# A change to a kernel

A Trainium2 kernel in raw Bass. Each change is traced through the code before it is run; then its result is given, and at the end why.

## The inputs

From the reference program:

~~~python
D_MODEL = 1024
BATCH = 1
SEQ = 512
DEPTH = 1
N_META = 16
BLOCK_Q = 128
EPS = 1e-6
NEG_INF = -1e30
SSM_WIDTH = D_MODEL // 2
SSM_GROUP = 16
SSM_GROUPS = SSM_WIDTH // SSM_GROUP
SSM_STATE = 64
DT_MIN = 1e-3
DT_MAX = 1e-1
ATT_HEADS = 4
QK_DIM = 64
V_DIM = 2 * QK_DIM
ATT_WIDTH = ATT_HEADS * V_DIM
QK_COLS = ATT_HEADS * 2 * QK_DIM
IN_COLS = SSM_WIDTH + 2 * QK_COLS + ATT_WIDTH + 2 * D_MODEL
SPLITS = (SSM_WIDTH,
          SSM_WIDTH + QK_COLS,
          SSM_WIDTH + 2 * QK_COLS,
          SSM_WIDTH + 2 * QK_COLS + ATT_WIDTH,
          SSM_WIDTH + 2 * QK_COLS + ATT_WIDTH + D_MODEL)
D_FF = ((8 * D_MODEL // 3 + 127) // 128) * 128
CONV_W = 3
DEPTH_2 = 2
CHUNK = 64
D_MIX = D_MODEL
GROUP_W = D_MIX // 4
NORM_EPS = 1e-6
MASK_VALUE = -1e30
GATE_FLOOR = 1e-20
A_KERNEL = 31
B_HEADS = 4
B_DK = GROUP_W // B_HEADS
B_DV = GROUP_W // B_HEADS
C_HEADS = 4
C_HEADDIM = GROUP_W // C_HEADS
C_GROUPS = 2
C_STATE = 128
C_CONV = 4
D_HEADS = 4
D_Q_RANK = 256
def setup_inputs(seed=0):
    out = dict(first_inputs(seed))
    for name, value in second_inputs(seed + 1).items():
        if name != "x":
            out[name + "_2"] = value
    return out
def setup_inputs(seed=0):
    import zlib
    import numpy as np
    out = dict(_drawn_inputs(seed))
    spreads = {}
    factors = {'ssm_a_re': 8.0,
     'ssm_a_im': 2.803,
     'ssm_log_dt': 2.808,
     'ssm_b_re': 3.942,
     'ssm_b_im': 3.935,
     'ssm_c_re': 3.981,
     'ssm_c_im': 3.941,
     'ssm_glu_b': 8.0,
     'q_norm_g': 4.218,
     'k_norm_g': 4.335,
     'subln_g': 3.981,
     'conv_b': 6.959,
     'post_norm_g_2': 3.042,
     'a_dw_b_2': 4.817,
     'a_ln_g_2': 8.0,
     'a_ln_b_2': 8.0,
     'a_pw_b_2': 5.95,
     'b_norm_g_2': 6.365,
     'c_norm_g_2': 3.848,
     'd_qa_g_2': 8.0,
     'd_kva_g_2': 8.0}
    for name, (base, spread) in spreads.items():
        noise = np.random.default_rng([zlib.crc32(name.encode()), seed]).standard_normal(out[name].shape)
        drawn = base * np.exp(spread * noise) if base else spread * noise
        out[name] = jnp.asarray(drawn.astype(out[name].dtype))
    for name, factor in factors.items():
        out[name] = (out[name] * factor).astype(out[name].dtype)
    return out
~~~

## The kernel

This version passes the check below. Parts that the changes do not touch are left out, as marked.

~~~python
from contextlib import ExitStack
import numpy as np
import concourse.bass as bass
from concourse import mybir
F32 = mybir.dt.float32
I32 = mybir.dt.int32
ACT = mybir.ActivationFunctionType
ALU = mybir.AluOpType
AX = mybir.AxisListType
P = 128
D = 1024
KD = D // P
NMETA = 16
SEQ = 512
T = SEQ + NMETA
H = T // 2
WSLOTS = 4
EPS = 1e-6
NFF = 22
FF0 = 12 + 4 + 16 + 2 + 8 + 8
# ... lines 21 to 34 left out
VEC2 = [("pre", 8), ("post", 8), ("dww", 2 * (TAPS + 1)), ("dwb", 2), ("lng", 2), ("lnb", 2), ("pwb", 2), ("lbl", 4),
        ("bng", 2), ("ccw", 24), ("ccb", 6), ("dtb", 1), ("alog", 1), ("dsk", 2), ("cng", 2), ("qag", 2), ("kvg", 1), ("isl", 1)]
CONSTS = [("ident", P), ("ones", P), ("pair64", P), ("mult", 28), ("lvl", 256), ("dist", T), ("mlamask", SEQ), ("causal", P),
# ... lines 38 to 47 left out
PHASE1 = ["u0", "u1", "u2", "u3", "q0", "q1", "nq0", "q2", "nq1", "q3", "nq2", "k0", "nq3", "tr0", "tr1", "tr2", "tr3",
# ... lines 49 to 56 left out
SWQ, SWR, SWK, SWV, SWP = 0, 768, 1024, 1280, 1536
WO = 4
UP1 = WO + NFF
def product_order():
    order = [(0, x) for x in (0, 3, 1, 2, 4, 5, 6)] + [(1, x) for x in range(7)]
    order += [(i, x) for i in (2, 3) for x in (0, 1, 2, 5, 6)] + [(2, 3), ("n", 0), (2, 4), (3, 3), (3, 4)]
    order += [(4, 0), (5, 0), ("n", 1), (4, 1), (5, 1)] + [(i, x) for i in (4, 5) for x in (4, 3, 2, 5, 6)]
    return order + [(i, x) for i in range(6, UP1 + 4) for x in range(7)]
def numbered(keys):
# ... lines 66 to 75 stand in the diff
    def __call__(self, name, add=1):
        self.base[name] = self.base.get(name, 0) + add
        return self.now(name)
    def now(self, name):
        return self.sems[name], self.base.get(name, 0)
def build(nc, a, out):
    with ExitStack() as ctx:
        def sb(name, shape, dt=F32):
            return ctx.enter_context(nc.sbuf_tensor(name, shape, dt))
        SEMS = {}
# ... lines 86 to 89 left out
        for b in range(8):
            sem(f"ba{b}")
# ... lines 92 to 100 left out
        for k in range(WSLOTS):
            sem(f"w_ready{k}")
            sem(f"w_free{k}")
        for name in ("par_in", "cst_in", "sc_far", "g_full", "ones_in", "eps_ready", "v_zero", "v_ready", "v_part", "o_turned", "v_fold", "s5_dt", "ys_gelu",
                     "out_done", "dve_step", "act_step", "pool_step", "sq_ready", "rms_root", "hn_ready", "s5_x", "s5_ph",
# ... lines 106 to 113 left out
        ring = sb("ring", [P, WSLOTS, 1024])
        X = sb("X", [P, KD, T])
        HN = sb("HN", [P, KD, T])
        R = sb("R", [P, T])
# ... lines 118 to 122 left out
        def c(name, lo=0, n=None, rows=P):
            s, e = CC[name]
            return cst[0:rows, s + lo:e if n is None else s + lo + n]
# ... lines 126 to 147 left out
        SS = cut(2 * 4 * (NB4 + 1), 2, 4, NB4 + 1)
# ... lines 149 to 151 left out
        COS = sb("COS", [P, SEQ])
        SIN = sb("SIN", [P, SEQ])
# ... lines 154 to 175 left out
        epsc = sb("epsc", [P, 4])
# ... lines 177 to 187 left out
        SA = cut(2 * 4 * 512, 2, 4, 512)
# ... lines 189 to 191 left out
        UU = cut(2 * 257, 2, 257)
# ... lines 193 to 195 left out
        UW = cut(4 * 257, 4, 257)
# ... lines 197 to 201 left out
        KH = NFF // 2
# ... lines 203 to 213 left out
        XK = X[:, :, NMETA:T]
        SW = V[:].rearrange("p a b -> p (a b)")[:, 0:NSW]
        PAR2 = V[:].rearrange("p a b -> p (a b)")[:, NSW:NSW + LAYERS * NV2].rearrange("p (l c) -> p l c", l=LAYERS)
        def v2(l, name, k=0, m=1, rows=P):
            s_ = V2[name][0] + k
            return PAR2[0:rows, l, s_:s_ + m]
# ... lines 220 to 272 left out
        HF = [slice(0, 256), slice(256, 512)]
        def bank(b):
            return PS[b // 2][:, b % 2, :]
# ... lines 276 to 283 left out
        def _(sp):
            n = Tally("sp", sp, SEMS)
            head = 3 * P + 28
            sp.dma_start(cst[:, 0:head], a["cst"][:, 0:head]).then_inc(SEMS["ones_in"], 16)
# ... lines 288 to 291 left out
            def load(k):
                if k >= WSLOTS:
                    sp.wait_ge(*n(f"w_free{k % WSLOTS}"))
                sp.dma_start(ring[:, k % WSLOTS, :], w[k]).then_inc(SEMS[f"w_ready{k % WSLOTS}"], 16)
# ... lines 296 to 300 left out
            sp.dma_start(cst[:, head:], a["cst"][:, head:]).then_inc(SEMS["cst_in"], 16)
# ... lines 302 to 309 left out
            for h, q in enumerate(HF):
                for t in range(KD):
                    sp.wait_ge(SEMS["x2"], (LAYERS - 1) * 2 * KD + h * KD + t + 1)
                    sp.dma_start(out[t][:, q], XK[:, t, q]).then_inc(SEMS["out_done"], 16)
            sp.wait_ge(SEMS["out_done"], 2 * 16 * KD)
        @block.tensor
        def _(pe):
# ... lines 317 to 320 left out
            def put(p, counted=True):
                pe.wait_ge(*n.now(f"free{p}"))
                if counted:
                    n.base[f"free{p}"] = n.base.get(f"free{p}", 0) + 1
            def slot(k):
                pe.wait_ge(*n(f"w_ready{k}", 16))
            def freed(ins, k):
                ins.then_inc(SEMS[f"w_free{k}"], 1)
            def norm_sum():
                put(0, False)
                for k in (0, 1, 2, 3, KD - 1):
                    if k < 4:
                        pe.wait_ge(*n("sq_ready"))
                    else:
                        pe.wait_ge(*n("sq_sum"))
# ... lines 336 to 420 left out
            over = {(0, 1): 3, (4, 1): 0, (4, 2): 1, (KD - 1, 2): 2}
# ... lines 422 to 452 left out
            def gate_half(k, h):
                if h == 0:
                    slot(k % 4)
                pe.wait_ge(*n.now(f"g_free{h}"))
# ... lines 457 to 534 left out
            for h in range(2):
                pe.wait_ge(*n.now(f"g_free{h}"))
# ... lines 537 to 578 left out
            def bank_free(at):
# ... lines 580 to 588 left out
                elif old[1] in (0, 3):
                    pe.wait_ge(SEMS["snap"], KEPT[old])
                else:
                    pe.wait_ge(SEMS["ff_u"], READ[old])
            half = [slice(14 + 257 * h, 271 + 257 * h) for h in range(2)]
            def product(i, x):
                at = AT[i, x]
                k = FF0 + 2 * (i - WO)
                sa, sv, s_ = k % WSLOTS, (k + 1) % WSLOTS, SA[:, i % 2]
                left = (ring[:, sa, 0:512], ring[:, sa, 512:1024], s_[:, 1], s_[:, 0], s_[:, 3], s_[:, 2], ring[:, sv, 512:1024])[x]
                rows = PJ[:, 12:20, :] if i < WO else HN[:, :, :]
                lo, hi = ([rows[:, r:r + 4, q] for q in half] for r in (0, 4))
# ... lines 601 to 610 left out
                over = []
                if at == 0:
                    over = [(FF0 - 2 * WO - 1) % WSLOTS]
                elif ORDER[at - 1][1] == 6:
                    k0 = FF0 + 2 * (ORDER[at - 1][0] - WO)
                    over = [(k0 + 1) % WSLOTS, k0 % WSLOTS]
                bank_free(at)
                for b in range(4):
                    if i == WO and x in (0, 1, 4):
                        pe.wait_ge(SEMS["hn_ready"], hn0 + {0: 1, 1: 5, 4: 9}[x] + b)
                    ins = mm(PS[at % 8 // 2][:, at % 2, 0:257], left[:, b * P:b * P + P], right[:, b, :], start=(b == 0), stop=(b == 3))
                    if over:
                        freed(ins, over.pop(0))
                ins.then_inc(SEMS["ff_p"], 1)
            def half_sum(h):
                at = AT["n", h]
                bank_free(at)
                pe.wait_ge(*n("sq_sum"))
                pe.wait_ge(SEMS["sq_ready"], n.base["sq_ready"] - (4 if h == 0 else 0))
                for k in range(6 - h, KD):
                    ins = mm(PS[at % 8 // 2][:, at % 2, 0:257], c("ones"), HN[:, k, half[h]], start=(k == 6 - h), stop=(k == KD - 1))
# ... lines 632 to 643 left out
            product(3, 4)
            product(4, 0)
            product(5, 0)
            half_sum(1)
            product(4, 1)
            product(5, 1)
            for i in (4, 5):
                for x in (4, 3, 2, 5, 6):
                    product(i, x)
# ... lines 653 to 669 stand in the diff
                            if steps[q][0] != m:
                                continue
                            b, w0 = steps[q][1], q * P
                            left = (ring[:, sa, w0:w0 + P], ring[:, sa, 512 + w0:512 + w0 + P], SA[:, j % 2, 1, w0:w0 + P],
                                    SA[:, j % 2, 0, w0:w0 + P], SA[:, j % 2, 3, w0:w0 + P], SA[:, j % 2, 2, w0:w0 + P],
                                    ring[:, sv, 512 + w0:512 + w0 + P])[x]
                            right = (hid[:, b, 0:256], hid[:, KH + b, 0:256], hid_t(1, b, 1)[:, 0], hid_t(0, b, 1)[:, 0],
                                     hid[:, KH + b, 256:512], hid_t(2, b, 1)[:, 0], hid_t(3, b, 1)[:, 0])[x]
                            at = AT[UP1 + m, x]
                            if b == 0:
                                bank_free(at)
                            ins = mm(PS[at % 8 // 2][:, at % 2, 0:256], left, right, start=(b == 0), stop=(b == KH - 1))
                            if b == KH - 1:
# ... lines 683 to 690 stand in the diff
                    pe.wait_ge(s, uses)
# ... lines 692 to 708 stand in the diff
                        slot(r)
                        take(b)
                    for i in range(lo, hi):
                        if j == 0:
                            chunk_in(i)
                        ins = mm(bank(b), ring[:, r, i * P:i * P + P], HN[:, i, 0:SEQ], start=(i == 0), stop=(i == KD - 1))
                        if i == 0 or (i == 1 and j == 0 and l == 0):
                            freed(ins, (r - 1 - i) % WSLOTS)
                    if hi == KD:
                        ins.then_inc(SEMS[f"ba{b}"], 1)
                def half(i):
                    part(10 + i // 2, 4 * (i % 2), 4 * (i % 2) + 4)
                def d_sums():
                    pe.wait_ge(*n("d_tok"))
                    take(2)
                    for b in range(2):
                        ins = mm(bank(2), c("ones"), SQD[:, b, :], start=(b == 0), stop=(b == 1))
                    ins.then_inc(SEMS["ba2"], 1)
                    take(3)
                    mm(bank(3), c("ones"), SQD[:, 2, :], start=True, stop=True).then_inc(SEMS["ba3"], 1)
                def d_query(h):
                    x = (6, 7, 2, 3)[h]
                    take(x)
# ... lines 732 to 734 left out
                    ins.then_inc(SEMS[f"ba{x}"], 1)
                def d_swapped():
                    take(5)
# ... lines 738 to 740 left out
                def d_keys(g):
                    for x in range(2):
                        take(4 + 2 * g + x)
                    for x in range(2):
                        b, hk = 4 + 2 * g + x, SWK + (2 * g + x) * 64
                        mm(bank(b)[64 * x:64 * x + 64], SW[:, hk:hk + 64], CK, start=True, stop=True).then_inc(SEMS[f"ba{b}"], 1)
                def d_values():
                    for x in range(2):
# ... lines 749 to 752 left out
                        ins.then_inc(SEMS[f"ba{2 + x}"], 1)
# ... lines 754 to 784 left out
                def b_level(i):
# ... lines 786 to 788 left out
                    for x in range(8):
                        cc, t = x // 4, x % 4
                        for hh in range(2):
# ... lines 792 to 795 left out
                            if x == 7:
                                ins.then_inc(SEMS[f"bd{6 + hh}" if i < 4 else f"ba{6 + hh}"], 1)
                def b_values():
                    pe.wait_ge(*n("b_tok"))
                    for x in range(2):
# ... lines 801 to 804 left out
                        ins.then_inc(SEMS[f"ba{6 + x}"], 1)
                def b_keys():
                    pe.wait_ge(*n("b_mul"))
                    for x in range(2):
# ... lines 809 to 812 left out
                        ins.then_inc(SEMS[f"ba{6 + x}"], 1)
# ... lines 814 to 841 left out
                def b_sums():
                    pe.wait_ge(*n("b_tok"))
                    for cc in range(2):
                        take(4 + cc)
                        mm(bank(4 + cc), c("pair64"), SQB[:, cc, :], start=True, stop=True).then_inc(SEMS[f"ba{4 + cc}"], 1)
# ... lines 847 to 866 left out
                def c_decay():
                    pe.wait_ge(*n("c_mul"))
                    for h in range(4):
                        take(2 + h)
                        mm(bank(2 + h), c("sel4", h * P, P, 4), AC4[0:4, :], start=True, stop=True).then_inc(SEMS[f"ba{2 + h}"], 1)
# ... lines 872 to 892 left out
                def c_states():
                    pe.wait_ge(*n("c_mul"))
                    pe.wait_ge(*n("c_tok"))
                    for x in range(2):
                        take(2 + x)
# ... lines 898 to 902 left out
                def c_out():
                    pe.wait_ge(*n("c_mul", 2))
                    pe.wait_ge(*n("c_cme"))
                    take(6)
                    take(7)
                    for e in range(2):
                        pair = [(g, 2 * g + (g + e) % 2, slice(64 * ((g + e) % 2), 64 * ((g + e) % 2) + 64)) for g in range(2)]
                        for t in range(4):
                            ts_ = slice(t * P, t * P + P)
                            for g, h, rows in pair:
                                ins = mm(bank(6 + g)[rows, ts_], XDT[:, t, h, :], DD[:, h, ts_], start=True, stop=(t == 0))
                            if t == 0:
                                continue
                            for g, h, rows in pair:
                                ins = mm(bank(6 + g)[rows, ts_], HS[:, t - 1, h * 64:h * 64 + 64], EAB[:, h, ts_], start=False, stop=True)
                                if t == 3 and e:
                                    ins.then_inc(SEMS[f"bd{6 + g}"], 1)
                def c_sums():
                    pe.wait_ge(*n("c_tok"))
# ... lines 922 to 933 stand in the diff
                pe.wait_ge(*n("small_in", 16))
                pe.wait_ge(*n("d_mul"))
                d_swapped()
                d_query(0)
                d_query(1)
                part(6)
                d_query(2)
                d_query(3)
                part(7)
# ... lines 943 to 945 left out
                part(8)
                part(9)
                pe.wait_ge(*n("d_tok"))
                pe.wait_ge(*n("d_q"))
                s, uses = n.now("bf4")
# ... lines 951 to 1028 left out
                for i in range(4):
                    j = NPROJ + i
                    slot(j % WSLOTS)
                    take(j % 2)
                    for x, src in enumerate((24, 25, 26, 27, 20, 21, 22, 23)):
# ... lines 1034 to 1036 left out
                        ins = mm(bank(j % 2), ring[:, j % WSLOTS, b * P:b * P + P], PJ2[:, src, :], start=(x == 0), stop=(x == KD - 1))
                        if x == 0:
                            freed(ins, (j - 1) % WSLOTS)
                    ins.then_inc(SEMS[f"ba{j % 2}"], 1)
                def tail(i, h, lo=0, hi=KD):
                    j = NPROJ + i
                    if lo == 0:
                        if h == 0:
                            slot(j % WSLOTS)
                        take(j % 2)
                    for x, src in enumerate((24, 25, 26, 27, 20, 21, 22, 23)):
                        if not lo <= x < hi:
                            continue
                        b = src - 20
# ... lines 1051 to 1069 stand in the diff
                def post_sum(h):
                    take(2)
                    pe.wait_ge(*n("y_sum"))
                    mm(bank(2)[:, 0:256], c("ones"), PJ2[:, KD - 2, HF[h]], start=True, stop=False)
                    pe.wait_ge(*n("y_sq", KD if h == 0 else 4))
                    mm(bank(2)[:, 0:256], c("ones"), PJ2[:, KD - 1, HF[h]], start=False, stop=True).then_inc(SEMS["ba2"], 1)
                def pre_sum(h):
                    take(3)
                    for k in range(KD):
                        pe.wait_ge(*n("sq_ready"))
                        ins = mm(bank(3)[:, 0:256], c("ones"), HN[:, k, HF[h]], start=(k == 0), stop=(k == KD - 1))
                    ins.then_inc(SEMS["ba3"], 1)
# ... lines 1082 to 1091 left out
                if l + 1 < LAYERS:
                    head(0, 0, 0, 4)
                    post_sum(1)
                    head(0, 0, 4, KD)
                    head(1, 0)
                    head(2, 0)
                    pre_sum(1)
                    head(3, 0)
# ... lines 1100 to 1102 left out
        def _(act):
            n = Tally("act", act, SEMS)
            af = nc.scalar.activation
            def step(ins):
                ins.then_inc(SEMS["act_step"], 1)
                act.wait_ge(*n("act_step"))
            def mark(name):
                act.drain().then_inc(SEMS[name], 1)
            act.wait_ge(SEMS["eps_ready"], 1)
            def log_exp():
                nc.scalar.preload_act_table_set("natural_log_exp_and_others")
            def norm(src, ready, nb=2, width=H):
                log_exp()
                for k in range(KD):
                    ready(k)
                    af(HN[:, k, 0:nb * width], src[:, k, :], ACT.Square).then_inc(SEMS["sq_ready"], 1)
                root(nb, width)
            def root(nb=2, width=H):
                act.wait_ge(*n("act_full0"))
                step(af(R[:, 0:nb * width].rearrange("p (a b) -> p a b", a=nb), PS[0][:, 0:nb, 0:width], ACT.Ln,
                        bias=epsc[:, 0:1], scale=1.0 / D))
                af(R[:, 0:nb * width], R[:, 0:nb * width], ACT.Exp, scale=-0.5).then_inc(SEMS["rms_root"], 1)
            log_exp()
            act.wait_ge(SEMS["par_in"], 16)
            af(s5c[:, 0, :], par1[:, V1["ldt"][0]:V1["ldt"][1]], ACT.Exp).then_inc(SEMS["s5_dt"], 1)
            for k in range(KD):
                act.wait_ge(SEMS[f"x_in{k}"], 16)
                af(HN[:, k, :], X[:, k, :], ACT.Square).then_inc(SEMS["sq_ready"], 1)
# ... lines 1131 to 1136 left out
            step(act.drain())
# ... lines 1138 to 1145 left out
            def square(dst):
                step(act.drain())
                af(R[:, :], PJ[:, dst, :], ACT.Square).then_inc(SEMS["qk_sq"], 1)
            def sqroot(name, j):
                p = BANK[name]
                act.wait_ge(*n(f"act_full{p}"))
                af(two(RT[:, j, :]), halves(p), ACT.Ln, bias=epsc[:, 0:1], scale=1.0 / 64).then_inc(SEMS[f"free{p}"], 1)
                step(act.drain())
                af(RT[:, j, :], RT[:, j, :], ACT.Exp, scale=-0.5).then_inc(SEMS["qk_root"], 1)
# ... lines 1155 to 1165 left out
            step(act.drain())
# ... lines 1167 to 1235 left out
            for k in range(2):
                act.wait_ge(*n(f"act_full{k}"))
                af(two(PJ[:, 12 + k, :]), halves(k), ACT.Tanh, scale=0.5).then_inc(SEMS[f"free{k}"], 1)
            act.wait_ge(*n("qk_n"))
            step(act.drain())
            af(PJ[:, 0:4, :], PJ[:, 0:4, :], ACT.Gelu_apprx_tanh).then_inc(SEMS["ys_gelu"], 1)
            def gate(k, h):
                act.wait_ge(*n("g_full"))
                af(PJ[:, 12 + k, h * H:h * H + H], PS[h][:, 1, 0:H], ACT.Tanh, scale=0.5).then_inc(SEMS[f"g_free{h}"], 1)
# ... lines 1245 to 1258 left out
            def weighed(h, t):
# ... lines 1260 to 1263 left out
                af(OR[0:rows, h * 5 + t, :], PS[1][0:rows, 0, 0:P], ACT.Copy, scale=rs).then_inc(SEMS["free1"], 1)
# ... lines 1265 to 1298 left out
            step(act.drain())
            step(af(st[:, OS:OS + 5 * HEADS], st[:, OS:OS + 5 * HEADS], ACT.Ln, bias=epsc[:, 0:1], scale=1.0 / P))
            af(st[:, OS:OS + 5 * HEADS], st[:, OS:OS + 5 * HEADS], ACT.Exp, scale=-0.5).then_inc(SEMS["o_root"], 1)
            gate(15, 1)
            for m in range(4):
                act.wait_ge(*n(f"act_full{m}"))
                af(two(TH[:, m, :]), halves(m), ACT.Tanh, scale=0.5, bias=glub2[:, m:m + 1]).then_inc(SEMS["glu_th"], 1)
            for h in range(HEADS):
                act.wait_ge(*n(f"act_full{h}"))
                af(PJ[:, h + 4, 0:NMETA], ps(h)[:, 0:NMETA], ACT.Copy, scale=lamc[:, 6:7])
                af(PJ[:, h + 4, NMETA:T], ps(h)[:, P:P + SEQ], ACT.Copy, scale=lamc[:, 6:7]).then_inc(SEMS[f"free{h}"], 1)
# ... lines 1310 to 1312 left out
            def square(k, q):
                act.wait_ge(*n("h_ready"))
                af(HN[:, k, q], X[:, k, q], ACT.Square).then_inc(SEMS["sq_ready"], 1)
            def half_rms(h):
                b, q = AT["n", h] % 8, half[h]
                act.wait_ge(*n("act_full0"))
                af(R[:, q], PS[b // 2][:, b % 2, 0:257], ACT.Ln, bias=epsc[:, 0:1], scale=1.0 / D).then_inc(SEMS["n_read"], 1)
                step(act.drain())
                af(R[:, q], R[:, q], ACT.Exp, scale=-0.5).then_inc(SEMS["rms_root"], 1)
# ... lines 1322 to 1324 left out
            def kept(i, x):
                at = AT[i, x]
                act.wait_ge(SEMS["ff_p"], DONE[i, x])
                af(SN[:, i % 2, x // 3], PS[at % 8 // 2][:, at % 2, 0:257], ACT.Copy, scale=0.5 if i < WO else 1.0)\
                    .then_inc(SEMS["snap"], 1)
# ... lines 1330 to 1340 left out
            kept(3, 0)
# ... lines 1342 to 1344 left out
            kept(2, 3)
# ... lines 1346 to 1348 left out
            kept(3, 3)
            square(7, half[1])
            square(6, half[1])
            kept(4, 0)
            kept(5, 0)
            half_rms(1)
            nc.scalar.preload_act_table_set("gelu_apprx_tanh_and_others")
            kept(4, 3)
            gelu()
            kept(5, 3)
            for i in range(6, UP1):
                kept(i, 0)
                gelu()
                kept(i, 3)
            gelu()
            act.wait_ge(*n("d_trig_arg"))
            af(COS[:, :], COS[:, :], ACT.Sin)
            af(SIN[:, :], SIN[:, :], ACT.Sin).then_inc(SEMS["d_trig"], 1)
            kept(UP1, 0)
            kept(UP1, 3)
            def full(b):
                act.wait_ge(*n(f"ba{b}"))
# ... lines 1371 to 1389 stand in the diff
                def head(j, q, w=256):
                    full(j % 2)
                    o = bank(j % 2)[:, 0:w]
                    if j < 3:
                        af(SQD[:, j, q], o, ACT.Square)
                        released(af(PJ2[:, (18, 19, 17)[j], q], o, ACT.Copy), j % 2)
                    else:
                        af(PJ2[:, 16, q], o, ACT.Copy)
                        released(af(KRR[rr, q], o[96:128], ACT.Copy), 1)
                def evac_gate(j, dst, x):
                    full(j % 2)
                    af(GT[x // 2][:, x % 2, :], bank(j % 2), ACT.Tanh, scale=0.5)
                    released(af(PJ2[:, dst, :], bank(j % 2), ACT.Copy), j % 2)
                def swapped():
                    full(5)
                    for h in range(HEADS):
                        ins = af(QR[rr, h, :], bank(5)[32 * h:32 * h + 32], ACT.Copy, scale=-(QKR ** -0.5))
                    released(ins, 5)
                def query(h):
                    x = (6, 7, 2, 3)[h]
                    full(x)
                    released(af(QF[0:QKR, h, :], bank(x)[0:QKR], ACT.Copy, scale=-(QKR ** -0.5)), x)
                    mark("d_qe")
                def d_exps(t):
                    act.wait_ge(*n("d_sc"))
                    x = SD[:, t, 0:t * P + P]
                    af(x, x, ACT.Exp, bias=sd[:, t:t + 1], scale=-1.0, accum_out=sd[:, 4 + t:5 + t])
# ... lines 1417 to 1421 left out
                def b_rect(i):
                    m = 1 << i
                    act.wait_ge(SEMS["b_zero"], 1)
                    full(6)
                    full(7)
                    for b in range(P // (2 * m)):
                        r0 = 2 * m * b
                        ins = af(BS[r0:r0 + m, :, :, r0 + m:r0 + 2 * m],
                                 PS[3][r0:r0 + m].rearrange("p h (x q) -> p h x q", x=8)[:, :, :, m * b:m * b + m], ACT.Copy)
                    released(ins, 6)
                    mark("bf7")
                    mark("b_act")
# ... lines 1434 to 1444 stand in the diff
                full(2)
                released(af(RD[:, 0, :], bank(2), ACT.Ln, bias=epsc[:, 0:1], scale=1.0 / 256), 2)
                full(3)
                released(af(RD[:, 1, :], bank(3), ACT.Ln, bias=epsc[:, 0:1], scale=1.0 / P), 3)
                step(act.drain())
                af(RD[:, :, :], RD[:, :, :], ACT.Exp, scale=-0.5).then_inc(SEMS["d_root"], 1)
                evac(4, 6)
                evac(5, 8, ACT.Tanh)
                mark("a_act")
                act.wait_ge(*n("c_dve"))
                step(af(R[0:4, 0:SEQ], R[0:4, 0:SEQ], ACT.Exp, scale=-1.0))
                af(LB2[0:4, 0:1], v2(l, "alog", rows=4), ACT.Exp)
                af(R[0:4, 0:SEQ], R[0:4, 0:SEQ], ACT.Ln, bias=epsc[0:4, 2:3]).then_inc(SEMS["c_act"], 1)
# ... lines 1458 to 1461 left out
                af(LB[:, 4:6], LB[:, 4:6], ACT.Tanh, scale=0.5).then_inc(SEMS["b_act"], 1)
# ... lines 1463 to 1467 left out
                for g in range(2):
                    for x in range(2):
                        b = 4 + 2 * g + x
                        full(b)
                        released(af(KF[0:64, 2 * g + x, :], bank(b)[64 * x:64 * x + 64], ACT.Copy), b)
                for x in range(2):
                    full(2 + x)
                    released(af(VD[:, 2 * x:2 * x + 2, :].rearrange("p a b -> p (a b)"), bank(2 + x), ACT.Copy), 2 + x)
# ... lines 1476 to 1481 left out
                for h in range(HEADS):
# ... lines 1483 to 1493 left out
                    if h == 2:
                        act.wait_ge(*n("a_dve"))
                        af(SQA[:, :, :], CA[:, :, :], ACT.Square).then_inc(SEMS["a_sq"], 1)
# ... lines 1497 to 1509 left out
                    if h == 2:
# ... lines 1511 to 1513 left out
                        step(act.drain())
                        af(RA, RA, ACT.Exp, scale=-0.5).then_inc(SEMS["a_act"], 1)
# ... lines 1516 to 1536 left out
                    if h == 2:
                        c_tanh(1)
                        act.wait_ge(*n("a_dve"))
                        af(SQA[:, :, :], CA[:, :, :], ACT.Tanh, scale=0.5).then_inc(SEMS["a_act"], 1)
# ... lines 1541 to 1563 left out
                af(WCOL[:, :, :], WCOL[:, :, :], ACT.Exp).then_inc(SEMS["c_act"], 1)
# ... lines 1565 to 1567 left out
                af(DD[:, :, :], DD[:, :, :], ACT.Exp).then_inc(SEMS["c_act"], 1)
                act.wait_ge(*n("b_dve"))
                af(SQB[:, :, :], ACC[:, :, :], ACT.Square).then_inc(SEMS["b_tok"], 1)
# ... lines 1571 to 1576 left out
                step(act.drain())
                af(RB[:, :, :], RB[:, :, :], ACT.Exp, scale=-0.5).then_inc(SEMS["b_act"], 1)
# ... lines 1579 to 1584 left out
                af(SQC[:, :, :], YC[:, :, :], ACT.Square).then_inc(SEMS["c_tok"], 1)
# ... lines 1586 to 1588 left out
                step(act.drain())
                af(RC[:, :, :], RC[:, :, :], ACT.Exp, scale=-0.5).then_inc(SEMS["c_act"], 1)
# ... lines 1591 to 1593 left out
                def evac_y(i, q, w=256):
                    full(i % 2)
                    af(PJ2[:, i, q], bank(i % 2)[:, 0:w], ACT.Square).then_inc(SEMS["y_sq"], 1)
                    released(af(HNY[:, i, q], bank(i % 2)[:, 0:w], ACT.Copy), i % 2)
                def half_root(b, q):
                    full(b)
                    released(af(R[:, q], bank(b)[:, 0:256], ACT.Ln, bias=epsc[:, 0:1], scale=1.0 / D), b)
                    step(act.drain())
                    af(R[:, q], R[:, q], ACT.Exp, scale=-0.5).then_inc(SEMS["rms_root"], 1)
                def squares(k0, q):
                    for k in range(k0, k0 + 4):
                        act.wait_ge(*n("x2"))
                        af(HN[:, k, q], XK[:, k, q], ACT.Square).then_inc(SEMS["sq_ready"], 1)
# ... lines 1607 to 1632 left out
        def _(pool):
            n = Tally("pool", pool, SEMS)
            tt = nc.gpsimd.tensor_tensor
            def step(ins):
                ins.then_inc(SEMS["pool_step"], 1)
                pool.wait_ge(*n("pool_step"))
# ... lines 1639 to 1670 left out
            for l in range(LAYERS):
                if l == 0:
                    pool.wait_ge(SEMS["o_norm"], 1)
                    pool.dma_start(PAR2[:, :, :], a["par2"]).then_inc(SEMS["par2_in"], 16)
# ... lines 1675 to 1698 left out
        def _(dve):
# ... lines 1700 to 1702 left out
            def link(ins):
                ins.then_inc(SEMS["dve_step"], 1)
                dve.wait_ge(*n("dve_step"))
            def mark(name):
                dve.drain().then_inc(SEMS[name], 1)
            def post(name):
                dve.sem_inc(SEMS[name], 1)
            def join():
                link(dve.drain())
# ... lines 1712 to 1717 left out
            def norm(x, gain, width, t0=0):
                dve.wait_ge(*n("rms_root"))
                for k in range(KD):
                    stt(HN[:, k, 0:width], x[:, k, :], gain(k), R[:, 0:width], ALU.mult, ALU.mult).then_inc(SEMS["hn_ready"], 1)
# ... lines 1722 to 1753 left out
            for k in range(5, KD):
                dve.wait_ge(SEMS["sq_ready"], k + 1)
# ... lines 1756 to 1760 left out
            sa, ca, ka = SIN[:, 0:448], COS[:, 0:448], T2[:, 0, 0:448]
# ... lines 1762 to 1820 left out
            for a_ in range(4):
# ... lines 1822 to 1825 left out
                s0, s1 = (SS[:, r, :, 1:NB4 + 1] for r in range(2))
# ... lines 1827 to 1908 left out
            def sums(i):
                k = FF0 + 2 * (i - WO)
                sa, sv = k % WSLOTS, (k + 1) % WSLOTS
                for k_ in (k, k + 1):
                    dve.wait_ge(SEMS[f"w_ready{k_ % WSLOTS}"], 16 * (k_ // WSLOTS + 1))
                a11, a12 = ring[:, sa, 0:512], ring[:, sa, 512:1024]
                a21, a22 = ring[:, sv, 0:512], ring[:, sv, 512:1024]
                s1, s2, s3, s4 = (SA[:, i % 2, x] for x in range(4))
# ... lines 1917 to 1949 left out
            def part(i, x, w=257):
                at = AT[i, x]
                dve.wait_ge(SEMS["ff_p"], DONE[i, x])
                return PS[at % 8 // 2][:, at % 2, 0:w]
            def kept(i, x, w=257):
                dve.wait_ge(SEMS["snap"], KEPT[i, x])
                return SN[:, i % 2, x // 3, 0:w]
            def kept_sums(i):
                return UW[:, 2 * (i % 2)], UW[:, 2 * (i % 2) + 1]
            def out_first(i):
                x0, (u2, _) = X[:, 2 * i, half[0]], kept_sums(i)
                s1 = kept(i, 0)
                link(tt(x0, x0, s1, ALU.add))
                stt(x0, part(i, 1), 0.5, x0, ALU.mult, ALU.add).then_inc(SEMS["ff_u"], 1)
                if i > 1:
                    mark("h_ready")
                stt(u2, part(i, 2), 0.5, s1, ALU.mult, ALU.add).then_inc(SEMS["ff_u"], 1)
                join()
            def out_over(i):
# ... lines 1969 to 1971 left out
                stt(x0, part(i, 4), 0.5, x0, ALU.mult, ALU.add).then_inc(SEMS["ff_u"], 1)
                mark("h_ready")
            def out_lower(i):
                x1, (u2, u3) = X[:, 2 * i + 1, half[0]], kept_sums(i)
                stt(u3, part(i, 5), 0.5, u2, ALU.mult, ALU.add).then_inc(SEMS["ff_u"], 1)
                join()
                link(tt(x1, x1, u3, ALU.add))
                stt(x1, part(i, 6), 0.5, x1, ALU.mult, ALU.add).then_inc(SEMS["ff_u"], 1)
# ... lines 1980 to 1986 left out
            def squares_added(k, q, value):
                dve.wait_ge(SEMS["sq_ready"], KD + value)
                link(tt(HN[:, k, q], HN[:, k, q], HN[:, k - 1, q], ALU.add))
            def half_norm2(h, k0):
                for k in range(k0, k0 + 4):
                    stt(HN[:, k, half[h]], X[:, k, half[h]], v1("g2", k), R[:, half[h]], ALU.mult, ALU.mult)\
                        .then_inc(SEMS["hn_ready"], 1)
# ... lines 1994 to 2019 left out
            dve.wait_ge(*n("rms_root"))
# ... lines 2021 to 2028 left out
            dve.wait_ge(*n("rms_root"))
# ... lines 2030 to 2047 left out
            lo, hi = quarters(HN[:, :, :])
# ... lines 2049 to 2052 left out
            for j in range(NFF):
# ... lines 2054 to 2056 left out
                s1, u2, u3 = kept(i, 0), UU[:, 0], UU[:, 1]
                tt(FA[:, 0:257], s1, part(i, 1), ALU.add).then_inc(SEMS["ff_u"], 1)
                tt(u2, s1, part(i, 2), ALU.add).then_inc(SEMS["ff_u"], 1)
                join()
                s5 = kept(i, 3)
                link(tt(u3, u2, s5, ALU.add))
                tt(FA[:, 257:514], u3, part(i, 4), ALU.add).then_inc(SEMS["ff_u"], 1)
# ... lines 2064 to 2070 left out
                tt(u3, u2, part(i, 5), ALU.add).then_inc(SEMS["ff_u"], 1)
                join()
                link(tt(BV[:, 255:512], u3, s5, ALU.add))
                tt(BV[:, 0:255], u3[:, 2:257], part(i, 6)[:, 2:257], ALU.add).then_inc(SEMS["ff_u"], 1)
# ... lines 2075 to 2095 left out
            post("d_trig_arg")
            dve.wait_ge(*n("d_trig"))
            link(ts(SIN[:, :], SIN[:, :], c("sgn"), None, ALU.mult))
            def total(m):
                i = UP1 + m
                u2, u3 = UU[:, 0, 0:256], UU[:, 1, 0:256]
                x0, x1 = X[:, 2 * m, NMETA:T], X[:, 2 * m + 1, NMETA:T]
                s1 = kept(i, 0, 256)
                link(tt(x0[:, 0:256], x0[:, 0:256], s1, ALU.add))
                tt(x0[:, 0:256], x0[:, 0:256], part(i, 1, 256), ALU.add).then_inc(SEMS["ff_u"], 1)
                tt(u2, s1, part(i, 2, 256), ALU.add).then_inc(SEMS["ff_u"], 1)
                join()
                s5 = kept(i, 3, 256)
                link(tt(u3, u2, s5, ALU.add))
                link(tt(x0[:, 256:512], x0[:, 256:512], u3, ALU.add))
                tt(x0[:, 256:512], x0[:, 256:512], part(i, 4, 256), ALU.add).then_inc(SEMS["ff_u"], 1)
                mark("x1_ready")
                tt(u3, u2, part(i, 5, 256), ALU.add).then_inc(SEMS["ff_u"], 1)
                link(tt(x1[:, 256:512], x1[:, 256:512], s5, ALU.add))
                tt(x1[:, 0:256], x1[:, 0:256], u3, ALU.add)
                link(tt(x1[:, 256:512], x1[:, 256:512], u3, ALU.add))
                tt(x1[:, 0:256], x1[:, 0:256], part(i, 6, 256), ALU.add).then_inc(SEMS["ff_u"], 1)
# ... lines 2118 to 2142 stand in the diff
                ts(CWH[:, 24:30], v2(l, "ccb", 0, 6), 0.5, None, ALU.mult)
                v.memset(HP[:, :, 0:30], 0.0)
                dve.wait_ge(*n("d_misc"))
                link(ts(DT4, PJ2[0:4, 16, :], v2(l, "dtb", rows=4), None, ALU.add))
                stt(R[0:4, 0:SEQ], DT4, -1.0, DT4, ALU.mult, ALU.max).then_inc(SEMS["c_dve"], 1)
                dve.wait_ge(*n("d_root"))
                for b in range(2):
                    stt(CQ[:, b, :], CQ[:, b, :], v2(l, "qag", b), RD[:, 0, :], ALU.mult, ALU.mult)
                stt(CK, CK, v2(l, "kvg"), RD[:, 1, :], ALU.mult, ALU.mult).then_inc(SEMS["d_mul"], 1)
                dve.wait_ge(*n("c_act"))
                link(stt(DT4, DT4, 0.0, R[0:4, 0:SEQ], ALU.max, ALU.add))
# ... lines 2154 to 2156 left out
                def taps(cc, lo, hi):
                    for tap in range(lo, hi):
                        x, w1 = HP[:, cc, tap:tap + SEQ], DWH[:, 32 * cc + tap:32 * cc + tap + 1]
                        if tap == 0:
                            link(ts(CA[:, cc, :], x, w1, v2(l, "dwb", cc), ALU.mult, ALU.add))
# ... lines 2162 to 2166 left out
                def scores(t):
                    w_ = t * P + P
                    got(2 + t % 2)
                    released(v.tensor_tensor_reduce(SD[:, t, 0:w_], bank(2 + t % 2)[:, 0:w_], c("mlamask", SEQ - w_, w_), 1.0, 3.0e38,
# ... lines 2171 to 2279 left out
                def xs(m):
# ... lines 2281 to 2450 left out
                def residual(q):
                    dve.wait_ge(*n("rms_root"))
                    for k in range(KD):
                        link(stt(PJ2[:, 8 + k, q], HNY[:, k, q], v2(l, "post", k), R[:, q], ALU.mult, ALU.mult))
                        tt(XK[:, k, q], XK[:, k, q], PJ2[:, 8 + k, q], ALU.add).then_inc(SEMS["x2"], 1)
                def half_norm(q):
                    dve.wait_ge(*n("rms_root"))
                    for k in range(KD):
                        stt(HN[:, k, q], XK[:, k, q], v2(l + 1, "pre", k), R[:, q], ALU.mult, ALU.mult).then_inc(SEMS["hn_ready"], 1)
# ... lines 2460 to 2486 left out
def layout(x):
# ... lines 2488 to 2502 left out
    down = f["w_down"][0].reshape(2, NFF // 2, P, 4, 2, P).transpose(3, 1, 4, 2, 0, 5).reshape(NFF // 2, 4, 2, P, 2, P)
# ... lines 2504 to 2601 left out
~~~

## The check

Each version is built for the chip and then run in the instruction-level simulator with its race detector on. The run must end, and the outputs must be finite and agree with the reference within bounds. A version can fail by a data race, a semaphore race, a deadlock, NaN or inf, wrong values, a read of memory that it has not written, or a refusal by the build. The simulator fills memory that was never written with NaN and refuses most reads of bytes that still belong to an earlier tile.

## Change 1, to the kernel above

~~~diff
--- before.py
+++ after.py
@@ -66,10 +66,11 @@
     return {key: k + 1 for k, key in enumerate(keys)}
 ORDER = product_order()
 AT = {key: k for k, key in enumerate(ORDER)}
-DONE = numbered(key for key in ORDER if key[0] != "n")
+LAST = UP1 + 3
+DONE = numbered([key for key in ORDER if key[0] not in ("n", LAST)] + [(LAST, x) for x in (0, 1, 2, 5, 6, 3, 4)])
 KEPT = numbered(key for key in ORDER if key[0] != "n" and key[1] in (0, 3))
 READ = numbered([(i, x) for i in (0, 1) for x in (1, 2, 4, 5, 6)] + [(i, x) for i in (2, 3) for x in (1, 2, 5, 6)]
-                + [(2, 4), (3, 4)] + [(i, x) for i in range(4, UP1 + 4) for x in (1, 2, 4, 5, 6)])
+                + [(2, 4), (3, 4)] + [(i, x) for i in range(4, LAST) for x in (1, 2, 4, 5, 6)] + [(LAST, x) for x in (1, 2, 5, 6, 4)])
 class Tally:
     def __init__(self, who, eng, sems):
         self.who, self.eng, self.sems, self.base = who, eng, sems, {}
@@ -653,17 +654,20 @@
             for i in range(6, UP1):
                 for x in range(7):
                     product(i, x)
-            for g in range(KH):
+            def down(g, xs):
                 j = NFF + g
                 sa, sv = (FF0 + 2 * j) % WSLOTS, (FF0 + 2 * j + 1) % WSLOTS
-                slot(sa)
-                slot(sv)
+                if xs[0] == 0:
+                    slot(sa)
+                    slot(sv)
                 if g < 3:
                     pe.wait_ge(*n("dt_ready"))
                 steps = [divmod(4 * g + q, KH) for q in range(4)]
-                over = [(sa - 1) % WSLOTS, (sa - 2) % WSLOTS]
+                over = [(sa - 1) % WSLOTS, (sa - 2) % WSLOTS] if xs[0] == 0 else []
+                if xs == (3,) and g == KH - 2:
+                    over = [(FF0 + 2 * (NFF + KH) - 1 - y) % WSLOTS for y in range(2)]
                 for m in sorted({m for m, _ in steps}):
-                    for x in range(7):
+                    for x in xs:
                         if x == 2 and m == steps[0][0]:
                             pe.wait_ge(*n("sa_ready"))
                         for q in range(4):
@@ -683,8 +687,10 @@
                                 ins.then_inc(SEMS["ff_p"], 1)
                             elif over:
                                 freed(ins, over.pop(0))
-            pe.wait_ge(SEMS["ff_u"], len(READ))
-            pe.wait_ge(SEMS["snap"], len(KEPT))
+            for g in range(KH - 2):
+                down(g, tuple(range(7)))
+            for g in (KH - 2, KH - 1):
+                down(g, (0, 1, 2, 5, 6))
             def take(b):
                 s, uses = n.now(f"bf{b}")
                 if uses:
@@ -692,17 +698,6 @@
                 n(f"bf{b}")
             turned = [0]
             for l in range(LAYERS):
-                if l == 0:
-                    take(0)
-                    for k in range(5, KD):
-                        if k == 5:
-                            pe.wait_ge(*n("sq_sum"))
-                            n("sq_ready", 6)
-                        else:
-                            pe.wait_ge(*n("sq_ready"))
-                        ins = mm(bank(0), c("ones"), HN[:, k, 0:SEQ], start=(k == 5), stop=(k == KD - 1))
-                    ins.then_inc(SEMS["ba0"], 1)
-                    n("hn_ready", KD)
                 def part(j, lo=0, hi=KD):
                     r, b = j % WSLOTS, j % 2
                     if lo == 0:
@@ -922,12 +917,43 @@
                     for g in range(2):
                         take(4 + g)
                         mm(bank(4 + g), c("ones"), SQC[:, g, :], start=True, stop=True).then_inc(SEMS[f"ba{4 + g}"], 1)
+                def head(j, h, lo=0, hi=KD, first=False):
+                    if lo == 0:
+                        if h == 0:
+                            slot(j)
+                        take(j % 2)
+                    for x in range(lo, hi):
+                        if j == 0:
+                            pe.wait_ge(*n("hn_ready"))
+                        ins = mm(bank(j % 2)[:, 0:256], ring[:, j, x * P:x * P + P], HN[:, x, HF[h]], start=(x == 0), stop=(x == KD - 1))
+                        if x == 0 and (j == 0) == (h == 0) and not first:
+                            freed(ins, (j - 1) % WSLOTS)
+                    if hi == KD:
+                        ins.then_inc(SEMS[f"ba{j % 2}"], 1)
+                def first_sum(h):
+                    take(3)
+                    pe.wait_ge(*n("sq_sum") if h == 0 else n.now("sq_sum"))
+                    for k in range(5, KD):
+                        if k > 5:
+                            pe.wait_ge(SEMS["sq_ready"], n.base["sq_ready"] + 8 + 2 * h)
+                        ins = mm(bank(3)[:, 0:256], c("ones"), HN[:, k, HF[h]], start=(k == 5), stop=(k == KD - 1))
+                    ins.then_inc(SEMS["ba3"], 1)
                 if l == 0:
-                    for j in range(4):
-                        part(j)
-                else:
-                    for j in range(4):
-                        head(j, 1)
+                    for g in (KH - 2, KH - 1):
+                        down(g, (3,))
+                    pe.wait_ge(SEMS["ff_u"], READ[LAST, 6])
+                    first_sum(0)
+                    for g in (KH - 2, KH - 1):
+                        down(g, (4,))
+                    pe.wait_ge(SEMS["snap"], len(KEPT))
+                    head(0, 0, first=True)
+                    first_sum(1)
+                    n("sq_ready", 10)
+                    pe.wait_ge(SEMS["ff_u"], len(READ))
+                    for j in (1, 2, 3):
+                        head(j, 0)
+                for j in range(4):
+                    head(j, 1)
                 d_sums()
                 part(4)
                 part(5)
@@ -1051,19 +1077,6 @@
                         ins = mm(bank(j % 2)[:, 0:256], ring[:, j % WSLOTS, b * P:b * P + P], PJ2[:, src, HF[h]],
                                  start=(x == 0), stop=(x == KD - 1))
                         if x == 0 and (i == 4) == (h == 0):
-                            freed(ins, (j - 1) % WSLOTS)
-                    if hi == KD:
-                        ins.then_inc(SEMS[f"ba{j % 2}"], 1)
-                def head(j, h, lo=0, hi=KD):
-                    if lo == 0:
-                        if h == 0:
-                            slot(j)
-                        take(j % 2)
-                    for x in range(lo, hi):
-                        if j == 0:
-                            pe.wait_ge(*n("hn_ready"))
-                        ins = mm(bank(j % 2)[:, 0:256], ring[:, j, x * P:x * P + P], HN[:, x, HF[h]], start=(x == 0), stop=(x == KD - 1))
-                        if x == 0 and (j == 0) == (h == 0):
                             freed(ins, (j - 1) % WSLOTS)
                     if hi == KD:
                         ins.then_inc(SEMS[f"ba{j % 2}"], 1)
@@ -1371,19 +1384,6 @@
             def released(ins, b):
                 ins.then_inc(SEMS[f"bf{b}"], 1)
             for l in range(LAYERS):
-                if l == 0:
-                    log_exp()
-                    for k in range(KD):
-                        if k % 2 == 0 and k:
-                            kept(UP1 + k // 2, 0)
-                            kept(UP1 + k // 2, 3)
-                        act.wait_ge(SEMS["x1_ready"], k + 1)
-                        af(HN[:, k, 0:SEQ], XK[:, k, :], ACT.Square).then_inc(SEMS["sq_ready"], 1)
-                    full(0)
-                    ins = af(R[:, 0:SEQ], bank(0), ACT.Ln, bias=epsc[:, 0:1], scale=1.0 / D)
-                    released(ins, 0)
-                    step(act.drain())
-                    af(R[:, 0:SEQ], R[:, 0:SEQ], ACT.Exp, scale=-0.5).then_inc(SEMS["rms_root"], 1)
                 def evac(j, dst, func=ACT.Copy):
                     full(j % 2)
                     released(af(PJ2[:, dst, :], bank(j % 2), func, scale=1.0 if func == ACT.Copy else 0.5), j % 2)
@@ -1434,11 +1434,34 @@
                 def c_tanh(m):
                     act.wait_ge(*n("c_dve"))
                     af(PJ2[:, 10 + m, :], CX[:, m % 3, :], ACT.Tanh).then_inc(SEMS["c_th"], 1)
+                def first_square(k, q):
+                    act.wait_ge(*n("x1_ready"))
+                    af(HN[:, k, q], XK[:, k, q], ACT.Square).then_inc(SEMS["sq_ready"], 1)
+                def first_root(q):
+                    full(3)
+                    released(af(R[:, q], bank(3)[:, 0:256], ACT.Ln, bias=epsc[:, 0:1], scale=1.0 / D), 3)
+                    step(act.drain())
+                    af(R[:, q], R[:, q], ACT.Exp, scale=-0.5).then_inc(SEMS["rms_root"], 1)
+                if l == 0:
+                    log_exp()
+                    for k in range(6):
+                        if k % 2 == 0 and k:
+                            kept(UP1 + k // 2, 0)
+                            kept(UP1 + k // 2, 3)
+                        first_square(k, slice(0, SEQ))
+                    kept(LAST, 0)
+                    first_square(6, HF[0])
+                    first_square(7, HF[0])
+                    kept(LAST, 3)
+                    first_root(HF[0])
+                    first_square(7, HF[1])
+                    first_square(6, HF[1])
+                    head(0, HF[0])
+                    first_root(HF[1])
+                    for j in (1, 2, 3):
+                        head(j, HF[0])
                 for j in range(4):
-                    if l == 0:
-                        head(j, slice(0, SEQ), SEQ)
-                    else:
-                        head(j, HF[1])
+                    head(j, HF[1])
                     if j == 2:
                         mark("d_tok")
                 mark("d_misc")
@@ -2118,25 +2141,48 @@
                 mark("x1_ready")
             n.base["sq_ready"] = KD + 12
             sums(UP1 + 2)
-            for m in range(4):
+            for m in range(3):
                 total(m)
                 for g in range(3 * m + 3, min(3 * m + 6, KH)):
                     sums(UP1 + g)
-                if m == 3:
-                    break
                 for k in range(2 * m, 2 * m + 2):
                     dve.wait_ge(*n("sq_ready"))
                     if k:
                         link(tt(HN[:, k, 0:SEQ], HN[:, k, 0:SEQ], HN[:, k - 1, 0:SEQ], ALU.add))
             post("sq_sum")
+            def first_norm(q):
+                dve.wait_ge(*n("rms_root"))
+                for k in range(KD):
+                    stt(HN[:, k, q], XK[:, k, q], v2(0, "pre", k), R[:, q], ALU.mult, ALU.mult).then_inc(SEMS["hn_ready"], 1)
+            u2, u3, u4 = UU[:, 0, 0:256], UU[:, 1, 0:256], UW[:, 0, 0:256]
+            x0, x1 = XK[:, 6, :], XK[:, 7, :]
+            s1 = kept(LAST, 0, 256)
+            link(tt(x0[:, HF[0]], x0[:, HF[0]], s1, ALU.add))
+            tt(x0[:, HF[0]], x0[:, HF[0]], part(LAST, 1, 256), ALU.add).then_inc(SEMS["ff_u"], 1)
+            mark("x1_ready")
+            tt(u2, s1, part(LAST, 2, 256), ALU.add).then_inc(SEMS["ff_u"], 1)
+            join()
+            tt(u3, u2, part(LAST, 5, 256), ALU.add).then_inc(SEMS["ff_u"], 1)
+            join()
+            link(tt(x1[:, HF[0]], x1[:, HF[0]], u3, ALU.add))
+            tt(x1[:, HF[0]], x1[:, HF[0]], part(LAST, 6, 256), ALU.add).then_inc(SEMS["ff_u"], 1)
+            mark("x1_ready")
+            s5 = kept(LAST, 3, 256)
+            tt(u4, u2, s5, ALU.add)
+            link(tt(u3, u3, s5, ALU.add))
+            link(tt(x1[:, HF[1]], x1[:, HF[1]], u3, ALU.add))
+            post("x1_ready")
+            link(tt(x0[:, HF[1]], x0[:, HF[1]], u4, ALU.add))
+            dve.wait_ge(SEMS["par2_in"], 16)
+            first_norm(HF[0])
+            tt(x0[:, HF[1]], x0[:, HF[1]], part(LAST, 4, 256), ALU.add).then_inc(SEMS["ff_u"], 1)
+            mark("x1_ready")
+            first_norm(HF[1])
             def got(b):
                 dve.wait_ge(*n(f"bd{b}"))
             def released(ins, b):
                 ins.then_inc(SEMS[f"bf{b}"], 1)
-            dve.wait_ge(SEMS["par2_in"], 16)
             for l in range(LAYERS):
-                if l == 0:
-                    norm(XK, lambda k: v2(l, "pre", k), SEQ)
                 tt(LB[:, 4:6], v2(l, "lbl", 2, 2), v2(l, "lbl", 0, 2), ALU.subtract).then_inc(SEMS["b_dve"], 1)
                 ts(DWH[:, :], v2(l, "dww", 0, 64), 0.5, None, ALU.mult)
                 ts(CWH[:, 0:24], v2(l, "ccw", 0, 24), 0.5, None, ALU.mult)
~~~

### Trace

1. Hunks.
 - Tables: `DONE` and `READ` renumber `LAST` = 29.
 - PE: `down(g, xs)` splits g = 9 and 10. The full wait on `ff_u`/`snap` is dropped. The full-width sum and `part(0..3)` go; `first_sum` (bank 3) and half-width `head` (banks 0, 1) come in.
 - DVE: `total(3)` is written out, with `u4` in `UW` and two `first_norm` calls.
 - Semaphores: `ff_p`, `ff_u`, `snap`, `x1_ready`, `sq_ready`, `rms_root`, `hn_ready`, `ba*`, `bf*`, `w_free*`.

2. Banks. `ORDER` holds 14+10+5+5+10 = 44 entries before i = 6, so `LAST` starts at 44+23*7 = 205. Banks for x = 0..6 are 5, 6, 7, 0, 1, 2, 3. Row m = 3 covers blocks 33..43: g = 8 does b = 0..2, g = 9 does 3..6, g = 10 does 7..10. Thus `start` and `bank_free` for every x of `LAST` stay in g = 8, which still runs all seven. Are open groups in banks 0 and 1 harmed by `first_sum(0)` starting in bank 3? The Trainium skill's PSUM page says a first matmul clears bits only in its own bank. They survive.

3. Completion numbers. `down(10, (0,1,2,5,6))` ends b = 10 in that order, then x = 3, then x = 4. `DONE` lists 0,1,2,5,6,3,4: equal. DVE increments `ff_u` for parts 1, 2, 5, 6, 4, equal to `READ`. ACT keeps 0 then 3, as in `KEPT`. `bank_free` looks back 8, at most to at = 203, so no reordered key is consulted.

4. Does late x = 3 or 4 read a freed ring slot? `left` for them is `SA[..., 0]` and `SA[..., 3]`; only x = 0, 1, 6 read the ring. g = 9 uses chunks 112, 113 (slots 0, 1), freed by the first matmuls of g = 10, after g = 9's x = 6. g = 10 uses slots 2, 3; `down(9, (3,))` frees (115-y)%4 = 3, 2, after g = 10's x = 6. DVE reads of those chunks precede the `sa_ready` wait at x = 2. No `sums` after g = 10 rewrites `SA`; the two parities hold g = 9 and g = 10.

5. Free counts. Before, `part(0)` freed 3 and 2, `part(1..3)` freed 0, 1, 2. Now the x = 3 pass frees 3 and 2, `head(0, 0, first=True)` frees nothing, `head(1..3, 0)` and `head(0, 1)` fail the parity test, and `head(1..3, 1)` free 0, 1, 2. `part(4)` frees 3. One release per chunk, and `slot(j)` only at h = 0.

6. Are banks reused before their readers finish? Bank 3: `READ[LAST, 6]` is waited before `first_sum(0)`. Bank 0: its reader is `kept(LAST, 3)`, and `snap` at `len(KEPT)` precedes `head(0, 0)`. Bank 1: DVE part 4, and `ff_u` at `len(READ)` precedes `head(1, 0)`. `first_sum(1)` takes bank 3 with uses = 1 and waits for `first_root`'s release. Banks 2, 4..7 come after all these waits.

7. `sq_ready`: six whole squares, then 6 and 7 on half 0 reach base+8; 7 and 6 on half 1 reach base+10. `first_sum` waits +8, then +10, and `n("sq_ready", 10)` matches. DVE takes six. `x1_ready`: totals give 6, then four marks in the order x0 low, x1 low, x1 high, x0 high. ACT squares 6, 7, 7, 6: the same order. The `post` is a sequencer increment, but the preceding `link` waited for completion.

8. `hn_ready`: the old code advanced PE by 8; DVE now gives 16 and `head(0, 0)` plus `head(0, 1)` take 16. The starting base is in left-out lines, but layer 1's `head` already counted from it.

9. Cycle check. DVE posts x1 high after snap of x = 3, which needs only PE's x = 3 pass. PE then does `first_sum(0)`, x = 4, and `head(0, 0)`, fed by `first_norm(HF[0])`, which needs the first root. DVE next reads part 4 and marks 10; ACT squares row 6 high, runs `head(0)`, then the second root. PE issues `head(0, 0)` before `first_sum(1)`: the same order. `head(2, 0)` waits for bank 0's release, which ACT has already issued. No cycle.

10. Values. Old: x1 low = u2+p5+p6, x1 high = u2+p5+s5, x0 high = u2+s5+p4. New: `u3` = u2+p5 feeds x1 low with p6; `u3`+s5 feeds x1 high; `u4` = u2+s5 then p4 feeds x0 high. They agree.

11. Same-engine reads on DVE. `u2` and `u3` are followed by `join()`. `u4` is unlinked, but the next `link(tt(u3...))` completes after it on the FIFO engine, and two more links precede its read. x1 low's last add is drained by `mark`, then ordered to `first_norm` through ACT, PE and `rms_root`. x0 high likewise before `first_norm(HF[1])`.

12. Halves against each other. `first_norm(HF[0])` writes `HN` columns 0:256 after `first_sum(0)` completed, since `rms_root` depends on it; `first_sum(1)` reads 256:512. The second root writes `R[256:512]` while DVE may read 0:256. Rows 6 and 7 of `SN` parity 1 were last read in `total(1)`, before ACT passed `x1_ready` 6. One correction: `SN` has no rows 6 and 7; the tile meant is `SN[:, 1]`, and the order holds.

13. Does a new write land on bytes that x = 3 or 4 still reads? ACT's `PJ2`/`SQD` writes follow `ba0`, after all `down` matmuls on in-order PE. `DWH`, `HP` follow `first_norm(HF[1])`, later still. `u4` in `UW` is written while x = 4 may read `hid[:, KH + b, 256:512]`; where `UW` and `hid` lie relative to each other is in left-out lines. `UW`'s own earlier users finished long before. `par2_in` is now waited before the first `v2(0, "pre")` read.

14. Weighing. Counts, banks, slots and arithmetic all agree, and no printed line gives a fault. The riskiest new access is `first_sum(0)` writing bank 3 while the other groups are open, closed by `pe.wait_ge(SEMS["ff_u"], READ[LAST, 6])`. Remaining doubt is the unseen placement of `UW` and hidden waiters on the changed counters. The forecast is a pass.

Verdict before the run: it passes the check (chance of passing: 82 in 100).

### Result

The version passed the check. It also gave the right result on a Trainium2 chip.

## Why change 1 passed

A near version failed with a data race:

~~~text
RaceCondition: Single-core race (core 0)
WRITE(ring) without proper synchronization with prior op READ(ring) which is PE instruction #2112, but this WRITE is only synchronized with PE instructions through #2111. The current op is SDMA packets on HWDGE queue of SP (qSPDynamicHW) engines 0,1,2,3,4,5,6,7,8,9,10,11,12,13,14,15 (#144 on engine 0).
Prior Instruction I-3288 :  PE Matmult out=[dt.float32@PS0_set+512:[[1024, 128], [1, 256]]] in=[dt.float32@HN_set+784:[[4224, 128], [1, 256]], dt.float32@ring_set+3200:[[4096, 128], [1, 128]]] start_tensor_calc=False stop_tensor_calc=False tile_size=(128, 128) tile_position=(0, 0) 
[cut]
~~~

From that version to this one:

~~~diff
--- before.py
+++ after.py
@@ -918,5 +918,5 @@
                         take(4 + g)
                         mm(bank(4 + g), c("ones"), SQC[:, g, :], start=True, stop=True).then_inc(SEMS[f"ba{4 + g}"], 1)
-                def head(j, h, lo=0, hi=KD):
+                def head(j, h, lo=0, hi=KD, first=False):
                     if lo == 0:
                         if h == 0:
@@ -927,5 +927,5 @@
                             pe.wait_ge(*n("hn_ready"))
                         ins = mm(bank(j % 2)[:, 0:256], ring[:, j, x * P:x * P + P], HN[:, x, HF[h]], start=(x == 0), stop=(x == KD - 1))
-                        if x == 0 and (j == 0) == (h == 0):
+                        if x == 0 and (j == 0) == (h == 0) and not first:
                             freed(ins, (j - 1) % WSLOTS)
                     if hi == KD:
@@ -947,5 +947,5 @@
                         down(g, (4,))
                     pe.wait_ge(SEMS["snap"], len(KEPT))
-                    head(0, 0)
+                    head(0, 0, first=True)
                     first_sum(1)
                     n("sq_ready", 10)
~~~

The place most easily broken is the count on `w_free3`. PE's x = 3 pass at g = `KH - 2` now sets `over` to slots 115 % 4 = 3 and 114 % 4 = 2, the two releases that the old `part(0)` made. `head(0, 0)` would satisfy `x == 0 and (j == 0) == (h == 0)` and release slot 3 again; `and not first`, with the call `head(0, 0, first=True)`, stops it. The next release of slot 3 then comes from `part(4)`, after `head(3, 1)`.

The near version lacked that guard. The surplus increment met SP's wait for the following load into slot 3. SP issues loads in chunk order, so that load still came after the slot 2 load, which waits for `head(3, 1)`'s first matmul. This fits "only synchronized with PE instructions through #2111". The unprotected read #2112 is at `ring_set+3200` = 3 * 1024 + 128 and `HN_set+784` = 528 + 256: `head(3, 1)`, x = 1.

The deciding rule is in the code: one `freed` per slot use, since `load` counts `w_free`. The message confirms the surplus.

The trace in hindsight. Step 5 decided it: it counted every release, and named `first=True` as freeing nothing.

Step 1, "The full wait on `ff_u`/`snap` is dropped": both waits are moved; the one on `ff_u` is split and stands before and after `head(0, 0)`, the one on `snap` stands whole before it.

Step 2, "open groups in banks 0 and 1": the x = 3 group in bank 0 is already complete before `first_sum(0)`; only x = 4 in bank 1 is open. Step 14's "other groups" is likewise one.

Step 9, "which ACT has already issued": PE may reach `head(2, 0)` earlier; ACT's release merely does not depend on it. Also in step 9, "which needs only PE's x = 3 pass": ACT issues `kept(LAST, 3)` after `first_square(7, HF[0])`, so that snap also needs DVE's x1 low mark; this makes no cycle.

Step 11, "two more links precede its read": only one more does, the link on x1 high; the third link is the read of `u4` itself. The order still holds.

Step 12, "while DVE may read 0:256": the second root waits for `first_sum(1)`, and so for DVE's last `x1_ready` mark, which drains after `first_norm(HF[0])`; DVE is no longer reading there.

Steps 3, 4, 8 and 13 lean partly on left-out lines. The pass settles, for the checker, the doubts about `UW` and the shared counters.

To carry over. When a change moves slot releases to an earlier loop and reuses a helper that also releases, count the increments per slot and generation. A surplus one lets the load after next overwrite a slot still being read.
